# A change to a kernel

A Trainium2 kernel in raw Bass. Each change is traced through the code before it is run; then its result is given, and at the end why.

## The inputs

From the reference program:

~~~python
D_MODEL = 1024
BATCH = 1
SEQ = 256
DEPTH = 1
MLSTM_HEADS = 4
MLSTM_WIDTH = D_MODEL
MLSTM_HEAD_DIM = MLSTM_WIDTH // MLSTM_HEADS
MLSTM_CHUNK = 64
CONV_WIDTH = 4
ATTN_PATTERNS = ((128, 1), (512, 4), (2048, 16))
ATTN_GROUP_HEADS = 4
ATTN_HEAD_DIM = 128
ATTN_HEADS = ATTN_GROUP_HEADS * len(ATTN_PATTERNS)
ATTN_WIDTH = ATTN_HEADS * ATTN_HEAD_DIM
ATTN_OUT_WIDTH = ATTN_GROUP_HEADS * ATTN_HEAD_DIM
ATTN_BLOCK = 128
ALIBI_MAX_BIAS = 8.0
N_EXPERTS = 16
N_EXPERT_GROUPS = 4
EXPERTS_PER_GROUP = N_EXPERTS // N_EXPERT_GROUPS
TOP_K = 2
D_FF_EXPERT = 512
IN_SPLITS = (MLSTM_WIDTH, MLSTM_WIDTH, MLSTM_WIDTH, MLSTM_WIDTH, 2 * MLSTM_HEADS,
             ATTN_WIDTH, ATTN_WIDTH, ATTN_WIDTH, D_MODEL, D_MODEL)
IN_COLS = sum(IN_SPLITS)
EPS = 1e-6
kernel_name = "hybrid_mlstm_dilated_alibi_moe_block"
_drawn_inputs = setup_inputs
def setup_inputs(seed: int = 0) -> dict:
    key = jax.random.key(seed)
    ks = jax.random.split(key, 24)
    nrm = lambda k, shape, s: jax.random.normal(k, shape, jnp.float32) * s
    D, H = D_MODEL, MLSTM_HEADS
    i_b = nrm(ks[5], (DEPTH, H), 0.1)
    f_b = jnp.linspace(3.0, 6.0, H, dtype=jnp.float32)[None, :] + nrm(ks[6], (DEPTH, H), 0.1)
    return {
        "x": nrm(ks[0], (BATCH, SEQ, D), 1.0),
        "c": nrm(ks[1], (BATCH, D), 1.0),
        "ada_w": nrm(ks[2], (DEPTH, D, 6 * D), 0.5 * D ** -0.5),
        "ada_b": nrm(ks[3], (DEPTH, 6 * D), 0.02),
        "w_in": nrm(ks[4], (DEPTH, D, IN_COLS), D ** -0.5),
        "mlstm_conv": nrm(ks[7], (DEPTH, CONV_WIDTH, 2 * MLSTM_WIDTH), CONV_WIDTH ** -0.5),
        "mlstm_gate_b": jnp.concatenate([i_b, f_b], axis=-1),
        "mlstm_norm_g": 1.0 + nrm(ks[8], (DEPTH, MLSTM_WIDTH), 0.02),
        "w_branch_m": nrm(ks[9], (DEPTH, MLSTM_WIDTH, D), MLSTM_WIDTH ** -0.5),
        "w_branch_a": nrm(ks[10], (DEPTH, ATTN_OUT_WIDTH, D), ATTN_OUT_WIDTH ** -0.5),
        "w_out": nrm(ks[11], (DEPTH, D, D), D ** -0.5),
        "router_w": nrm(ks[12], (D, N_EXPERTS), D ** -0.5),
        "router_b": nrm(ks[13], (N_EXPERTS,), 0.01),
        "w_gate_e": nrm(ks[14], (DEPTH, N_EXPERTS, D, D_FF_EXPERT), D ** -0.5),
        "w_up_e": nrm(ks[15], (DEPTH, N_EXPERTS, D, D_FF_EXPERT), D ** -0.5),
        "w_down_e": nrm(ks[16], (DEPTH, N_EXPERTS, D_FF_EXPERT, D), D_FF_EXPERT ** -0.5),
        "norm_mix_g": 1.0 + nrm(ks[17], (DEPTH, D), 0.02),
        "norm_ffn_g": 1.0 + nrm(ks[18], (DEPTH, D), 0.02),
        "final_norm_g": 1.0 + nrm(ks[19], (D,), 0.02),
    }
def setup_inputs(seed=0):
    import zlib
    import numpy as np
    out = dict(_drawn_inputs(seed))
    spreads = {}
    factors = {'mlstm_norm_g': 8.0, 'norm_mix_g': 5.663, 'norm_ffn_g': 2.811, 'final_norm_g': 2.838}
    for name, (base, spread) in spreads.items():
        noise = np.random.default_rng([zlib.crc32(name.encode()), seed]).standard_normal(out[name].shape)
        drawn = base * np.exp(spread * noise) if base else spread * noise
        out[name] = __import__('jax').numpy.asarray(drawn.astype(out[name].dtype))
    for name, factor in factors.items():
        out[name] = (out[name] * factor).astype(out[name].dtype)
    return out
~~~

## The kernel

This version passes the check below. Parts that the changes do not touch are left out, as marked.

~~~python
import math
from contextlib import ExitStack
import concourse.bass as bass
from concourse import mybir
ALU = mybir.AluOpType
ACT = mybir.ActivationFunctionType
F32 = mybir.dt.float32
F32R = mybir.dt.float32r
I32 = mybir.dt.int32
AX_X = mybir.AxisListType.X
P = 128
D = 1024
KT = D // P
T = 256
TT = T // P
NB = 512
KB = 4
EPS = 1e-6
NEG = -1e30
MH, MD = 4, 256
AH, AD, AG = 12, 128, 3
AM = AH // AG
PATTERNS = ((128, 1), (512, 4), (2048, 16))
NE, FF = 16, 512
GROUPS, PER = 4, 4
SLOTS = 64
VISITS = T // SLOTS
RAW, RING = 4, 3
IF_AT = 4 * D
IF_N = 2 * MH
IN_GROUPS = (
    [("qk", c, True) for c in range(0, 2 * D, NB)]
    + [("vm", c, False) for c in range(2 * D, 3 * D, NB)]
    + [("qa", c, True) for c in range(IF_AT + IF_N, IF_AT + IF_N + 1536, NB)]
    + [("ka", c, True) for c in range(IF_AT + IF_N + 1536, IF_AT + IF_N + 3072, NB)]
    + [("va", c, False) for c in range(IF_AT + IF_N + 3072, IF_AT + IF_N + 4608, NB)]
    + [("o", c, False) for c in range(3 * D, 4 * D, NB)]
    + [("gm", c, True) for c in range(IF_AT + IF_N + 4608, IF_AT + IF_N + 4608 + D, NB)]
    + [("ga", c, True) for c in range(IF_AT + IF_N + 4608 + D, IF_AT + IF_N + 4608 + 2 * D, NB)]
)
GROUP_LIST = IN_GROUPS + [("bm", 0, True), ("bm", NB, True), ("ba", 0, True), ("ba", NB, True),
                          ("wo", 0, False), ("wo", NB, False)]
EARLY = 3
BLOCKS = [(_g, _h * KB, _h == 0, _h == 1) for _h in range(2) for _g in range(EARLY)]
for _g, (_kind, _c, _cm) in list(enumerate(GROUP_LIST))[EARLY:]:
    _halves = 1 if _kind == "ba" else 2
    for _h in range(_halves):
        BLOCKS.append((_g, _h * KB, _h == 0, _h == _halves - 1))
LAST_BLOCK = {g: b for b, (g, _, _, end) in enumerate(BLOCKS) if end}
NBLK = len(BLOCKS)
BLK_IN = 2 * len(IN_GROUPS)
AHEAD = RING - 1
CONV_AT = {3: (0, 0), 4: (0, 1), 5: (1, 0), 6: (1, 1), 7: (2, 0), 8: (3, 0), 9: (3, 1), 10: (2, 1)}
GATES_AT, CUMSUM_AT, GATE_T_AT, GATE_BACK_AT = 9, 11, 12, 13
SCORE_M_AT = [14 + 2 * h for h in range(MH)]
VALUE_M_AT = [15 + 2 * h for h in range(MH)]
M_SCALE_AT = 22
MASKS_AT = 24
SCORE_A_AT = [28, 31, 34, 37]
TURN_A_AT = [30, 33, 36, 39]
VALUE_A_AT = [31, 34, 37, 40]
M_OUT_AT = 35
M_TURN_AT = [BLK_IN - 2, BLK_IN - 1]
FFN_COL_AT, SHIFT_LOGIT_AT = 42, 43
BCAST_AT = {44: 0, 46: 3}
ADA_FIRST = 8
ADA_REST = 16
ADA_PE = (0, 4)
ADA_DVE = (1, 5, 2, 3, 6, 7)
ADA_AT = {s: ADA_FIRST + i for i, s in enumerate([12, 13, 14, 15, 17, 18, 19, 21, 22, 23, 25, 26, 27, 30, 33, 36])}
STREAM = ([("ada", a) for a in (0, 1, 4, 5)] + [("w", 0), ("w", 1), ("ada", 2), ("ada", 3), ("w", 2)]
          + [("ada", 6), ("ada", 7), ("w", 3)])
for _s in range(2, NBLK):
    if _s + AHEAD < NBLK:
        STREAM.append(("w", _s + AHEAD))
    if _s in ADA_AT:
        STREAM.append(("ada", ADA_AT[_s]))
POS = {item: n for n, item in enumerate(STREAM)}
CHUNKS = 8
PAIR_CHUNKS = (("gate", 0), ("up", 0), ("gate", 1), ("up", 1), ("down", 0), ("down", 1))
BODY = 8
def build(nc, A, out):
    with ExitStack() as ctx:
        base = (nc.sbuf_base + 63) // 64 * 64
        ctx.enter_context(nc.sbuf_tensor("arena", [P, (nc.sbuf_usable_end - base) // 4 - 32], F32))
        K = 1024
        def at(name, kib, shape, dt=F32):
            return nc.alloc_sbuf_tensor_at(name, shape, dt, offset=base + int(kib * K))
        small_at = [192 * K]
        def small(name, shape, dt=F32):
            n = 4
            for s in shape[1:]:
                n *= s
            t = nc.alloc_sbuf_tensor_at(name, shape, dt, offset=base + small_at[0])
            small_at[0] += (n + 31) // 32 * 32
            assert base + small_at[0] <= nc.sbuf_usable_end - 256, (name, small_at[0])
            return t
        def sem(name):
            return ctx.enter_context(nc.semaphore(name))
        raw = [at(f"raw{i}", 8 * i, [P, KB, NB]) for i in range(RAW)]
        hi = [at(f"hi{i}", 32 + 8 * i, [P, KB, NB], F32R) for i in range(RING)]
        lo = [at(f"lo{i}", 56 + 8 * i, [P, KB, NB], F32R) for i in range(RING)]
        u_hi = at("u_hi", 80, [P, KT, T], F32R)
        u_lo = at("u_lo", 88, [P, KT, T], F32R)
        hm_hi = at("hm_hi", 80, [P, KT, T], F32R)
        hm_lo = at("hm_lo", 88, [P, KT, T], F32R)
        qk_m = at("qk_m", 96, [P, 2 * KT, T])
        v_m = at("v_m", 112, [P, TT, D])
        sig_o = at("sig_o", 96, [P, TT, D])
        sig_gm = at("sig_gm", 104, [P, KT, T])
        sig_ga = at("sig_ga", 112, [P, KT, T])
        acc_a = at("acc_a", 120, [P, 2 * D])
        u_f32 = at("u_f32", 128, [P, KT, T])
        x_t = at("x_t", 136, [P, KT, T])
        q_a = at("q_a", 120, [P, AH, T])
        k_a = at("k_a", 132, [P, AH, T])
        v_a = at("v_a", 144, [P, TT, AH * AD])
        y_hi = at("y_hi", 120, [P, KT, T], F32R)
        y_lo = at("y_lo", 128, [P, KT, T], F32R)
        x_in = at("x_in", 156, [P, TT, D])
        prob = at("prob", 156, [P, 1152])
        ha_hi = at("ha_hi", 156, [P, AM, T], F32R)
        ha_lo = at("ha_lo", 160, [P, AM, T], F32R)
        h_m = at("h_m", 164, [P, TT, D])
        x_res = at("x_res", 164, [P, TT, D])
        mod = at("mod", 172, [P, 4, D])
        ha_f32 = at("ha_f32", 188, [P, AM, T])
        ring = [at(f"ring{i}", k, [P, KT * FF]) for i, k in enumerate((80, 140, 104, 0, 16, 32, 48, 64))]
        scratch = at("scratch", 96, [P, TT, D])
        x_hat = at("x_hat", 120, [P, TT, D])
        x_res_t = [at("x_res_t0", 160, [P, KB, T]), at("x_res_t1", 128, [P, KB, T])]
        squares = at("squares", 138, [P, NB])
        xe_t = at("xe_t", 128, [P, KT, 2 * SLOTS])
        y_e = at("y_e", 132, [P, D])
        he = at("he", 136, [P, FF])
        sg = at("sg", 138, [P, FF])
        rt = at("rt", 156, [P, 16, TT, NE])
        zeros = at("zeros", 158, [P, NB])
        onehot = at("onehot", 160, [P, TT, 2 * SLOTS])
        he_t = at("he_t", 161, [P, 2, FF // P, SLOTS])
        scat = [at("scat0", 176, [P, T + 2]), at("scat1", 188, [P, T + 2])]
        slot_off = at("slot_off", 178, [P, VISITS, NE])
        rw_scaled = at("rw_scaled", 179, [P, KT, NE])
        slot_tab = at("slot_tab", 189.5, [P, TT, VISITS * NE + 2])
        comb_tab = at("comb_tab", 190.25, [P, TT, VISITS * NE + 2])
        fin_g = at("fin_g", 172, [P, D])
# ... lines 147 to 163 left out
        st = small("st", [P, 40])
        chan = small("chan", [P, 3, KT])
        w_if = small("w_if", [P, KT, IF_N])
        wif = small("wif", [P, KT, 2 * IF_N], F32R)
# ... lines 168 to 179 left out
        ps = [ctx.enter_context(nc.psum_tensor(f"ps{i}", [P, 512], F32)) for i in range(8)]
# ... lines 181 to 188 left out
        pe_side, act_side, dve_side = sem("pe_side"), sem("act_side"), sem("dve_side")
# ... lines 190 to 199 left out
        def plan():
            pe, act, dve = order["pe"], order["act"], order["dve"]
            pe += ["x_t", "vec_t", "mod_col0"]
            act += ["c_silu", "x_ss", "x_sqrt", "x_up", "u_hi0"]
            dve += ["x_var", "x_norm", "vec", "chan0", "u_f32_0", "u_lo0"]
            for s in range(NBLK):
# ... lines 206 to 271 left out
        def after(eng, *events):
            for e in events:
                engine, count = where[e]
                eng.wait_ge(side_sem[engine], count)
        def event(ins, name):
            engine, count = where[name]
            made[engine] += 1
            assert made[engine] == count, (name, made[engine], count)
            ins.then_inc(side_sem[engine], 1)
        def stepper(eng, s):
            count = [0]
            def step(ins):
                count[0] += 1
                ins.then_inc(s, 1)
                eng.wait_ge(s, count[0])
            return step
        conv_order = [g for g, half in CONV_AT.values() if half == 1]
        def evac_engine(g):
            return "dve" if GROUP_LIST[g][0] in ("qk", "bm", "ba", "wo") else "act"
        def banks_of(g):
            n = g if g < EARLY else (g - EARLY) % 2
            return 2 * n, 2 * n + 1
        def evacuated(eng, g):
            e = evac_engine(g)
            groups = [x for x in range(len(GROUP_LIST)) if evac_engine(x) == e]
            if e == "dve":
                groups = conv_order + groups[len(conv_order):]
            eng.wait_ge(evac_dve if e == "dve" else evac_act, groups.index(g) + 1)
        def raw_here(eng, item):
            n = POS[item]
            eng.wait_ge(raw_loaded[n % RAW], 16 * (n // RAW + 1))
            return raw[n % RAW]
        def used_up(eng, item):
            kind, n = item
            if kind == "w":
                eng.wait_ge(lo_ready, n + 1)
            elif n in ADA_PE:
                eng.wait_ge(ada_turned, ADA_PE.index(n) + 1)
            else:
                eng.wait_ge(ada_done, ada_count(n))
        def ada_count(a):
            return ADA_DVE.index(a) + 1 if a < ADA_FIRST else a + 1 - len(ADA_PE)
        def block_source(item):
            kind, n = item
            if kind == "ada":
                c, h = n // 2, n % 2
                return A["ada_w"][0].rearrange("(p k) n -> p k n", k=KT)[:, KB * h:KB * (h + 1), c * NB:(c + 1) * NB]
            g, k0, _, _ = BLOCKS[n]
            name, c, _ = GROUP_LIST[g]
            w = {"bm": "w_branch_m", "ba": "w_branch_a", "wo": "w_out"}.get(name, "w_in")
            return A[w][0].rearrange("(k p) n -> p k n", p=P)[:, k0:k0 + KB, c:c + NB]
        def hm_bank(h, k):
            return ps[(0, 1, 4, 5)[2 * h + k // 2]][:, (k % 2) * T:(k % 2 + 1) * T]
# ... lines 325 to 343 left out
            def load_half(c, h):
                matrix, m = PAIR_CHUNKS[c % per_pair]
                w = matrices[matrix][(2 * (c // per_pair) + m) % NE].rearrange("(k p) n -> p k n", p=P)
                k = w.shape[1] // 2
                dst = ring[c % CHUNKS][:].rearrange("p (k n) -> p k n", k=2 * k)
                sp.dma_start(dst[:, h * k:(h + 1) * k, :], w[:, h * k:(h + 1) * k, :]).then_inc(ring_loaded[c % CHUNKS], 16)
            def load_chunk(c):
                load_half(c, 0)
                load_half(c, 1)
            def refill(v, js):
                for j in js:
                    matrix, m = PAIR_CHUNKS[j % per_pair]
                    n = NE * v + (2 * (j // per_pair) + m + 1)
                    if matrix == "down":
                        sp.wait_ge(down_done, n)
                        load_chunk(CHUNKS + j)
                    elif matrix == "gate":
                        for h, used in enumerate((gate_up_half, gate_up_done)):
                            sp.wait_ge(used, n)
                            load_half(CHUNKS + j, h)
                            load_half(CHUNKS + j + 1, h)
            sp.wait_ge(block_done, BLK_IN + 4)
            load_chunk(0)
            load_chunk(1)
            after(sp, "y_lo1")
            load_chunk(2)
            for n in range(2):
                used_up(sp, STREAM[-1])
                load_chunk(3 + n)
            sp.wait_ge(block_done, NBLK)
            for c in range(5, CHUNKS):
                load_chunk(c)
            after(sp, "x1_1_t1")
            sp.dma_start(fin_g[:], A["final_norm_g"].rearrange("(a n) -> a n", a=1).broadcast_to([P, D])).then_inc(fin_loaded, 16)
            per_visit = 3 * NE
            refill(0, range(per_visit - CHUNKS))
            after(sp, "many")
            again = sp.value_load(many_i[0:1, 0:1], min_val=0, max_val=1)
            with sp.If(again == 1):
                refill(0, range(per_visit - CHUNKS, per_visit))
                with sp.Fori(1, VISITS - 1) as v:
                    refill(v, range(per_visit))
                refill(VISITS - 1, range(per_visit - CHUNKS))
            for t in range(TT):
                sp.wait_ge(out_ready, t + 1)
                sp.dma_start(out[0, t * P:(t + 1) * P, :], scratch[:, t, :]).then_inc(stored, 16)
            sp.wait_ge(stored, 16 * TT)
        @block.gpsimd
        def _(pool):
            step = stepper(pool, pool_step)
            step(nc.gpsimd.memset(ones[:], 1.0))
            step(nc.gpsimd.memset(neg_tri[:], 0.0))
            nc.gpsimd.affine_select(out=ident[:], in_=neg_tri[:], compare_op=ALU.not_equal, fill=1.0, base=0,
                                    pattern=[[-1, P]], channel_multiplier=1).then_inc(consts_ready, 1)
            nc.gpsimd.affine_select(out=tri_le[:], in_=ones[:], compare_op=ALU.is_ge, fill=0.0, base=0,
                                    pattern=[[1, P]], channel_multiplier=-1).then_inc(consts_ready, 1)
            pool.wait_ge(consts_ready, 2)
            nc.gpsimd.affine_select(out=neg_tri[:], in_=neg_tri[:], compare_op=ALU.is_ge, fill=NEG, base=0,
                                    pattern=[[1, P]], channel_multiplier=-1).then_inc(consts_ready, 1)
            nc.gpsimd.iota(dist_i, pattern=[[-1, T]], base=P, channel_multiplier=1).then_inc(consts_ready, 1)
            nc.gpsimd.memset(mod[:], 0.0).then_inc(acc_zero, 1)
            after(pool, "a_prob3")
            nc.gpsimd.iota(slot_id, pattern=[[1, SLOTS]], base=0, channel_multiplier=0,
                           allow_small_or_imprecise_dtypes=True).then_inc(consts_ready, 1)
            nc.gpsimd.affine_select(out=tri_lt, in_=ones[:], compare_op=ALU.is_ge, fill=0.0, base=-1,
                                    pattern=[[1, P]], channel_multiplier=-1).then_inc(consts_ready, 1)
        @block.scalar
        def _(act):
            A_ = nc.scalar.activation
            step = stepper(act, act_step)
            def split_hi(b):
                src = raw_here(act, ("w", b))
                if b >= RING:
                    act.wait_ge(block_done, b - RING + 1)
                nc.scalar.copy(hi[b % RING][:], src[:]).then_inc(hi_ready, 1)
            act.dma_start(rows[0:64, :], A["mlstm_conv"][0].rearrange("j (c p) -> (j c) p", p=P)).then_inc(rows_loaded, 16)
            act.dma_start(rows[64:72, :], A["norm_mix_g"][0].rearrange("(c p) -> c p", p=P)).then_inc(rows_loaded, 16)
            act.dma_start(rows[72:80, :], A["mlstm_norm_g"][0].rearrange("(c p) -> c p", p=P)).then_inc(rows_loaded, 16)
            act.dma_start(rows[80:96, :], A["ada_b"][0, 0:2 * D].rearrange("(c p) -> c p", p=P)).then_inc(rows_loaded, 16)
            act.dma_start(rows[96:104, :], A["norm_ffn_g"][0].rearrange("(c p) -> c p", p=P)).then_inc(rows_loaded, 16)
            act.wait_ge(c_loaded, 16)
            event(A_(cs[:], cs[:], ACT.Silu), "c_silu")
            act.wait_ge(x_loaded, 16)
            step(A_(h_m[:, 0, :], x_in[:, 0, :], ACT.Square, accum_out=st[:, 0:1]))
            event(A_(h_m[:, 0, :], x_in[:, 1, :], ACT.Square, accum_out=st[:, 1:2]), "x_ss")
            after(act, "x_var")
            event(A_(st[:, 4:6], st[:, 2:4], ACT.Sqrt), "x_sqrt")
            act.dma_start(w_if[:], A["w_in"][0].rearrange("(k p) n -> p k n", p=P)[:, :, IF_AT:IF_AT + IF_N]).then_inc(small_loaded, 16)
            act.dma_start(gate_b[:], A["mlstm_gate_b"][0:1, :].broadcast_to([P, IF_N])).then_inc(small_loaded, 16)
            act.dma_start(rw[:], A["router_w"].rearrange("(k p) n -> p k n", p=P)).then_inc(small_loaded, 16)
            act.dma_start(rb[:], A["router_b"].rearrange("(a n) -> a n", a=1).broadcast_to([P, NE])).then_inc(small_loaded, 16)
            after(act, "x_t")
            for n in range(4):
                ins = nc.scalar.copy(x_t[:, 2 * n:2 * n + 2, :], ps[4 + n][:].rearrange("p (c t) -> p c t", c=2))
            event(ins, "x_up")
            def u_split_hi(j):
                after(act, f"chan{j}")
                for k in range(KB * j, KB * (j + 1)):
                    ins = A_(u_hi[:, k, :], x_t[:, k, :], ACT.Identity, scale=chan[:, 2, k:k + 1], bias=chan[:, 0, k:k + 1])
                event(ins, f"u_hi{j}")
            split_hi(0)
            u_split_hi(0)
            split_hi(1)
            for s in range(NBLK):
                if s + AHEAD < NBLK:
                    split_hi(s + AHEAD)
                if s == 1:
                    u_split_hi(1)
                    act.wait_ge(small_loaded, 64)
                    event(nc.scalar.copy(wif[:, :, 0:IF_N], w_if[:]), "wif_hi")
                if s in CONV_AT:
                    gq, half = CONV_AT[s]
                    act.wait_ge(block_done, LAST_BLOCK[gq] + 1)
                    for c in range(2 * half, 2 * half + 2):
                        ins = A_(qk_m[:, 4 * gq + c, :], ps[banks_of(gq)[half]][:, (c % 2) * T:(c % 2 + 1) * T], ACT.Copy,
                                 scale=vec[:, 3 * 16 + 4 * gq + c:3 * 16 + 4 * gq + c + 1])
                    event(ins, f"conv{s}")
                if s - 1 in CONV_AT and CONV_AT[s - 1][1] == 1:
                    gq = CONV_AT[s - 1][0]
                    evacuated(act, gq)
                    A_(qk_m[:, 4 * gq:4 * gq + 4, :], qk_m[:, 4 * gq:4 * gq + 4, :], ACT.Silu).then_inc(qk_ready, 1)
                g, _, _, end = BLOCKS[s]
                kind, _, _ = GROUP_LIST[g]
                if end and evac_engine(g) == "act":
                    act.wait_ge(block_done, s + 1)
                    first = min(x for x, (n, _, _) in enumerate(GROUP_LIST) if n == kind)
                    j = g - first
                    banks = banks_of(g)
                    func = ACT.Sigmoid if kind in ("o", "gm", "ga") else ACT.Copy
                    if kind == "o" and j == 0:
                        after(act, "m_val3")
                    if kind == "gm" and j == 0:
                        after(act, "m_val3")
                    if kind == "qa" and j == 0:
                        after(act, "u_lo1")
                    dst = {"vm": v_m, "va": v_a, "o": sig_o, "qa": q_a, "ka": k_a, "gm": sig_gm, "ga": sig_ga}[kind]
                    for n, bank in enumerate(banks):
                        if kind in ("vm", "va", "o"):
                            view, src = dst[:, n, j * NB:(j + 1) * NB], ps[bank][:]
                        else:
                            view = dst[:, 4 * j + 2 * n:4 * j + 2 * n + 2, :]
                            src = ps[bank][:].rearrange("p (c t) -> p c t", c=2)
                        ins = A_(view, src, func)
                    ins.then_inc(evac_act, 1)
                if s == GATES_AT:
                    after(act, "gate_abs")
                    event(A_(gm[:, m_tmp], gm[:, m_abs], ACT.Exp, scale=-1.0), "gate_exp")
                    after(act, "gate_1p")
                    event(A_(gm[:, m_abs], gm[:, m_tmp], ACT.Ln), "gate_ln")
                if s == GATE_BACK_AT:
                    after(act, "m_neg")
                    event(A_(gm[:, m_floor], gm[:, m_tmp], ACT.Exp), "floor")
                if s in SCORE_M_AT:
                    h = SCORE_M_AT.index(s)
                    after(act, f"m_log{h}")
                    event(A_(w_m, w_m, ACT.Exp), f"m_exp{h}")
                if s in VALUE_M_AT:
                    h = VALUE_M_AT.index(s)
                    after(act, f"m_val{h}")
                    for t in range(TT):
                        nc.scalar.copy(gm[:, m_den, t, h:h + 1], ps[6 + t][:, MD:MD + 1])
                        nc.scalar.copy(h_m[:, t, h * MD:(h + 1) * MD], ps[6 + t][:, 0:MD])
                        ins = A_(bias_a[:], ps[6 + t][:, 0:MD], ACT.Square, accum_out=gm[:, m_ss, t, h:h + 1])
                        if t == 0:
                            step(ins)
                    event(ins, f"m_num{h}")
                if s == M_SCALE_AT:
                    after(act, "m_var")
                    event(A_(gm[:, m_tmp], gm[:, m_abs], ACT.Sqrt), "m_sqrt")
                if s in TURN_A_AT:
                    h = TURN_A_AT.index(s)
                    after(act, f"a_turn{h}")
                    for n in range(AG):
                        ins = nc.scalar.copy(turned[:, n, :], ps[4 + n][:, 0:384])
# ... lines 518 to 594 left out
                for q in range(BODY // 2):
                    work_pair(i, q)
            after(act, "many")
            again = act.value_load(many_i[0:1, 0:1], min_val=0, max_val=1)
            with act.If(again == 1):
                with act.Fori(NE // BODY, VISITS * NE // BODY) as i:
                    for q in range(BODY // 2):
                        work_pair(i, q)
            A_(st[:, 31:32], st[:, 2:3], ACT.Sqrt)
            for t in range(TT):
                after(act, f"x2_t{t}")
                event(A_(x_hat[:, t, :], x_res[:, t, :], ACT.Square, accum_out=st[:, 16 + t:17 + t]), f"x2_ss{t}")
                after(act, f"x2_var{t}")
                event(A_(st[:, 20 + t:21 + t], st[:, 18 + t:19 + t], ACT.Sqrt), f"x2_sqrt{t}")
        @block.vector
        def _(dve):
            V = nc.vector
            step = stepper(dve, dve_step)
            ramp = rt[:, 15, 0, :]
            def split_lo(b):
                dve.wait_ge(hi_ready, b + 1)
                src = raw[POS[("w", b)] % RAW]
                V.tensor_tensor(lo[b % RING][:], src[:], hi[b % RING][:].bitcast(F32), ALU.subtract
                                ).then_inc(lo_ready, 1)
            def ada(a):
                src = raw_here(dve, ("ada", a))
                fresh = a < ADA_FIRST and (a % 2 == 0 or a - 1 in ADA_PE)
                if a % 2 and not fresh:
                    dve.wait_ge(ada_done, ada_count(a - 1))
                if a == ADA_FIRST:
                    dve.wait_ge(bias_loaded, 16)
                col = (a // 2) * NB
                dst = acc_a[:, col:col + NB] if a < ADA_FIRST else (
                    mod[:, (col - 2 * D) // D, (col % D):(col % D) + NB])
                for k in range(KB):
                    kk = KB * (a % 2) + k
                    if fresh and k == 0:
                        ins = V.tensor_scalar(dst, src[:, k, :], cs[:, kk:kk + 1], None, ALU.mult)
                    else:
                        ins = V.scalar_tensor_tensor(out=dst, in0=src[:, k, :], scalar=cs[:, kk:kk + 1], in1=dst,
                                                     op0=ALU.mult, op1=ALU.add)
                    if k < KB - 1:
                        step(ins)
                    else:
                        ins.then_inc(ada_done, 1)
            def inv_rms(ss, var, name):
                event(V.tensor_scalar(var, ss, 1.0 / D, EPS, ALU.mult, ALU.add), name)
            after(dve, "x_ss")
            inv_rms(st[:, 0:2], st[:, 2:4], "x_var")
            after(dve, "x_sqrt")
            step(V.reciprocal(st[:, 6:8], st[:, 4:6]))
            for t in range(TT):
                ins = V.tensor_scalar(x_in[:, t, :], x_in[:, t, :], st[:, 6 + t:7 + t], None, ALU.mult)
            event(ins, "x_norm")
            after(dve, "c_silu")
            def modulate(j, bank):
                if j == 0:
                    after(dve, "vec_t")
                    event(V.tensor_copy(vec[:], ps[0][:, 0:104]), "vec")
                    after(dve, "vec")
                after(dve, f"mod_col{j}")
                half = slice(KB * j, KB * (j + 1))
                step(V.tensor_tensor(chan[:, 0:2, half], ps[bank][:, 0:2 * KT].rearrange("p (a k) -> p a k", a=2)[:, :, half],
                                     vec[:, 80:96].rearrange("p (a k) -> p a k", a=2)[:, :, half], ALU.add))
                event(V.scalar_tensor_tensor(out=chan[:, 2, half], in0=chan[:, 1, half], scalar=1.0,
                                             in1=vec[:, 64 + KB * j:68 + KB * j], op0=ALU.add, op1=ALU.mult), f"chan{j}")
                after(dve, "x_up", f"chan{j}")
                for k in range(KB * j, KB * (j + 1)):
                    ins = V.tensor_scalar(u_f32[:, k, :], x_t[:, k, :], chan[:, 2, k:k + 1], chan[:, 0, k:k + 1],
                                          ALU.mult, ALU.add)
                event(ins, f"u_f32_{j}")
            def u_split_lo(j):
                after(dve, f"u_f32_{j}", f"u_hi{j}")
                half = slice(KB * j, KB * (j + 1))
                event(V.tensor_tensor(u_lo[:, half, :], u_f32[:, half, :], u_hi[:, half, :].bitcast(F32), ALU.subtract),
                      f"u_lo{j}")
            ada(1)
            ada(5)
            split_lo(0)
            modulate(0, 1)
            u_split_lo(0)
            split_lo(1)
            ada(2)
            ada(3)
            for s in range(NBLK):
                if s + AHEAD < NBLK and s != 1:
                    split_lo(s + AHEAD)
                if s == 0:
                    ada(6)
                    ada(7)
                    split_lo(EARLY)
                    modulate(1, 7)
                if s == 1:
                    u_split_lo(1)
                    after(dve, "wif_hi")
                    event(V.tensor_tensor(wif[:, :, IF_N:2 * IF_N], w_if[:], wif[:, :, 0:IF_N].bitcast(F32), ALU.subtract),
                          "wif_lo")
                if s in CONV_AT:
                    gq, half = CONV_AT[s]
                    after(dve, f"conv{s}")
                    for back in (1, 2, 3):
                        for c in range(2 * half, 2 * half + 2):
                            tap = (3 - back) * 16 + 4 * gq + c
                            src = ps[banks_of(gq)[half]][:, (c % 2) * T:(c % 2 + 1) * T]
                            dst = qk_m[:, 4 * gq + c, back:T]
                            ins = V.scalar_tensor_tensor(out=dst, in0=src[:, 0:T - back], scalar=vec[:, tap:tap + 1],
                                                         in1=dst, op0=ALU.mult, op1=ALU.add)
                        if back < 3 or half == 0:
                            step(ins)
                    if half == 1:
                        ins.then_inc(evac_dve, 1)
                g, _, _, end = BLOCKS[s]
                kind, col, _ = GROUP_LIST[g]
                banks = banks_of(g)
                if end and kind in ("bm", "ba", "wo") and s < NBLK - 1:
                    dve.wait_ge(block_done, s + 1)
                if end and kind == "bm":
                    j = col // NB
                    for n, bank in enumerate(banks):
                        view = sig_gm[:, 4 * j + 2 * n:4 * j + 2 * n + 2, :]
                        ins = V.tensor_tensor(view, ps[bank][:].rearrange("p (c t) -> p c t", c=2), view, ALU.mult)
                    ins.then_inc(evac_dve, 1)
                if end and kind == "ba":
                    j = col // NB
                    for n, bank in enumerate(banks):
                        view = sig_ga[:, 4 * j + 2 * n:4 * j + 2 * n + 2, :]
                        ins = V.tensor_tensor(view, ps[bank][:].rearrange("p (c t) -> p c t", c=2), view, ALU.mult)
                    ins.then_inc(evac_dve, 1)
                    evacuated(dve, g)
                    half = slice(KB * j, KB * (j + 1))
                    event(V.tensor_tensor(sig_gm[:, half, :], sig_gm[:, half, :], sig_ga[:, half, :], ALU.add), f"y_f32_{j}")
                    after(dve, f"y_hi{j}")
                    event(V.tensor_tensor(y_lo[:, half, :], sig_gm[:, half, :], y_hi[:, half, :].bitcast(F32), ALU.subtract),
                          f"y_lo{j}")
                if end and kind == "wo":
                    j = col // NB
                    if j == 0:
                        dve.wait_ge(x_again, 16)
                        for t in range(TT):
                            ins = V.tensor_tensor(scratch[:, t, col:col + NB], ps[banks[t]][:], mod[:, 0, col:col + NB], ALU.mult)
                        ins.then_inc(evac_dve, 1)
                        evacuated(dve, g)
                        for t in range(TT):
                            view = x_res[:, t, col:col + NB]
                            ins = V.tensor_tensor(view, view, scratch[:, t, col:col + NB], ALU.add)
                        event(ins, "x1_0")
                        V.memset(slot_tab[:, :, VISITS * NE:VISITS * NE + 2], -1.0)
                        V.memset(comb_tab[:, :, VISITS * NE:VISITS * NE + 2], 0.0)
                        for j in range(NE):
                            V.memset(ramp[:, j:j + 1], float(NE - j))
                        for v in range(VISITS):
                            V.memset(slot_off[:, v, :], -1.0 - v * SLOTS)
                        V.memset(scat[1][:], 0.0).then_inc(scat_ready, 1)
                        event(V.memset(zeros[:], 0.0), "zero")
                    else:
                        for t in range(TT):
                            if t == 0:
# ... lines 752 to 762 left out
                if s in ADA_AT:
                    ada(ADA_AT[s])
                if s == MASKS_AT:
                    dve.wait_ge(consts_ready, 4)
# ... lines 767 to 905 left out
            def one_hot_first(src3, best, key, dst3, width):
                step(V.tensor_reduce(best, src3, AX_X, ALU.max))
                for t in range(TT):
                    ins = V.scalar_tensor_tensor(out=key[:, t, :], in0=src3[:, t, :], scalar=best[:, t:t + 1],
                                                 in1=ramp[:, 0:width], op0=ALU.is_equal, op1=ALU.mult)
                step(ins)
                step(V.tensor_reduce(best, key, AX_X, ALU.max))
                for t in range(TT):
                    ins = V.tensor_scalar(dst3[:, t, :], key[:, t, :], best[:, t:t + 1], None, ALU.is_equal)
                step(ins)
# ... lines 916 to 949 left out
            def build_onehot(p):
                V.tensor_copy(w_pair[:], comb_tab[:, :, bass.ds(2 * p, 2)])
                for t in range(TT):
                    for s in range(2):
                        ins = V.tensor_scalar(onehot[:, t, s * SLOTS:(s + 1) * SLOTS], slot_id,
                                              slot_tab[:, t, bass.ds(2 * p + s, 1)], None, ALU.is_equal)
                ins.then_inc(onehot_ready, 1)
            def evacuate_slots(p, side):
                dve.wait_ge(slots_turned, p + 1)
                V.tensor_copy(scat[side][:], ps[6][:, 0:T + 2]).then_inc(scat_ready, 1)
            def weigh(n, s, side):
                dve.wait_ge(sg_ready, n + (s + 1))
                rows_s = slice(64 * s, 64 * s + 64)
                V.scalar_tensor_tensor(out=he[rows_s, :], in0=ps[4 + s][rows_s, :], scalar=scat[side][rows_s, T + s:T + s + 1],
                                       in1=sg[rows_s, :], op0=ALU.mult, op1=ALU.mult).then_inc(he_ready, 1)
            def work_pair(i, q):
                p, n = BODY // 2 * i + q, BODY * i + 2 * q
                evacuate_slots(p, q % 2)
                dve.wait_ge(scat_ready, p + 2)
                weigh(n, 0, q % 2)
                build_onehot(p + 1)
                weigh(n, 1, q % 2)
                for s in range(2):
                    dve.wait_ge(down_done, n + (s + 1))
                    for h in range(2):
                        ins = V.tensor_copy(y_e[64 * s:64 * s + 64, h * NB:(h + 1) * NB],
                                            ps[7 if s == 0 else 4][64 * h:64 * h + 64, :])
                    ins.then_inc(y_ready, 1)
            dve.wait_ge(consts_ready, 6)
            build_onehot(0)
            event(V.tensor_scalar(many_i[:, 0:1], many[:, 0:1], float(SLOTS), None, ALU.is_gt), "many")
            with dve.Fori(0, NE // BODY) as i:
                for q in range(BODY // 2):
                    work_pair(i, q)
            after(dve, "many")
            again = dve.value_load(many_i[0:1, 0:1], min_val=0, max_val=1)
            with dve.If(again == 1):
                with dve.Fori(NE // BODY, VISITS * NE // BODY) as i:
                    for q in range(BODY // 2):
                        work_pair(i, q)
            for t in range(TT):
                dve.wait_ge(moe_done, t + 1)
                for h in range(2):
                    ins = V.tensor_tensor(scratch[:, t, h * NB:(h + 1) * NB], ps[2 * t + h][:],
                                          mod[:, 3, h * NB:(h + 1) * NB], ALU.mult)
                step(ins)
                event(V.tensor_tensor(x_res[:, t, :], x_res[:, t, :], scratch[:, t, :], ALU.add), f"x2_t{t}")
            dve.wait_ge(fin_loaded, 16)
            for t in range(TT):
                after(dve, f"x2_ss{t}")
                inv_rms(st[:, 16 + t:17 + t], st[:, 18 + t:19 + t], f"x2_var{t}")
                after(dve, f"x2_sqrt{t}")
                step(V.reciprocal(st[:, 22 + t:23 + t], st[:, 20 + t:21 + t]))
                V.scalar_tensor_tensor(out=scratch[:, t, :], in0=x_res[:, t, :], scalar=st[:, 22 + t:23 + t],
                                       in1=fin_g[:], op0=ALU.mult, op1=ALU.mult).then_inc(out_ready, 1)
        @block.tensor
        def _(pe):
            mm, tr = nc.tensor.matmul, nc.tensor.transpose
            pe.wait_ge(consts_ready, 2)
            def ada_pe(a):
                src = raw_here(pe, ("ada", a))
                for c in range(KB):
                    n = (a // 2) * KB + c
                    for k in range(KB):
                        kk = KB * (a % 2) + k
                        ins = mm(ps[1][:, n:n + 1], src[:, k, c * P:(c + 1) * P], cs[:, kk:kk + 1],
                                 start=(a == 0 and c == 0 and k == 0), stop=False, skip_group_check=True)
                ins.then_inc(ada_turned, 1)
            def mod_columns(j, m, bank):
                pe.wait_ge(ada_done, ada_count((1, 5, 3, 7)[2 * j + m]))
                for c in range(KB):
                    n = KT * m + KB * j + c
                    ins = mm(ps[bank][:, n:n + 1], acc_a[:, n * P:(n + 1) * P], ones[:, 0:1],
                             start=(j == 1 and m == 0 and c == 0), stop=True, skip_group_check=True)
                if m == 1:
                    event(ins, f"mod_col{j}")
            after(pe, "c_silu")
            ada_pe(0)
            after(pe, "x_norm")
            for k in range(KT):
                for t in range(TT):
                    ins = tr(ps[4 + k // 2][:, (k % 2) * T + t * P:(k % 2) * T + (t + 1) * P],
                             x_in[:, t, k * P:(k + 1) * P], ident[:])
            event(ins, "x_t")
            pe.wait_ge(rows_loaded, 80)
            event(tr(ps[0][:, 0:104], rows[0:104, :], ident[0:104, 0:104]), "vec_t")
            mod_columns(0, 0, 1)
            ada_pe(4)
            mod_columns(0, 1, 1)
            for s, (g, k0, first, end) in enumerate(BLOCKS):
                kind, _, channel_major = GROUP_LIST[g]
                if s == 0:
                    after(pe, "u_lo0", "x_up")
                if s == EARLY:
                    after(pe, "u_lo1")
                if first and g >= EARLY:
                    evacuated(pe, g - EARLY if g < EARLY + 2 else g - 2)
                if g == 21:
                    after(pe, f"hm_lo{k0 // KB}")
                if g == 23:
                    after(pe, "ha_lo")
                if g == 25:
                    after(pe, f"y_lo{k0 // KB}")
                x_hi, x_lo = {"bm": (hm_hi, hm_lo), "ba": (ha_hi, ha_lo), "wo": (y_hi, y_lo)}.get(kind, (u_hi, u_lo))
                pe.wait_ge(lo_ready, s + 1)
                w_hi, w_lo = hi[s % RING], lo[s % RING]
                banks = banks_of(g)
                if channel_major:
                    for c in range(4):
                        dst = ps[banks[c // 2]][:, (c % 2) * T:(c % 2 + 1) * T]
                        cols = slice(c * P, (c + 1) * P)
                        for k in range(KB):
                            for n, (w, x) in enumerate(((w_hi, x_hi), (w_hi, x_lo), (w_lo, x_hi))):
                                ins = mm(dst, w[:, k, cols], x[:, k0 + k, :],
                                         start=(first and c % 2 == 0 and k == 0 and n == 0),
                                         stop=(end and k == KB - 1 and n == 2), skip_group_check=True)
                else:
                    for t in range(TT):
                        rows_t = slice(t * P, (t + 1) * P)
                        for k in range(KB):
                            for n, (w, x) in enumerate(((w_hi, x_hi), (w_hi, x_lo), (w_lo, x_hi))):
                                ins = mm(ps[banks[t]][:], x[:, k0 + k, rows_t], w[:, k, :],
                                         start=(first and k == 0 and n == 0), stop=(end and k == KB - 1 and n == 2))
                        if s == NBLK - 1 and t == 0:
                            event(ins, "wo_t0")
                ins.then_inc(block_done, 1)
                if s == EARLY - 2:
                    mod_columns(1, 0, 7)
                if s == EARLY - 1:
                    mod_columns(1, 1, 7)
                if s == GATES_AT:
                    after(pe, "wif_lo")
                    for t in range(TT):
                        at_t = t * 2 * IF_N
                        for k in range(KT):
                            mm(ps[6][:, at_t:at_t + 2 * IF_N], u_hi[:, k, t * P:(t + 1) * P], wif[:, k, :],
                               start=(k == 0), stop=(k == KT - 1), skip_group_check=True)
                            ins = mm(ps[6][:, at_t:at_t + IF_N], u_lo[:, k, t * P:(t + 1) * P], wif[:, k, 0:IF_N],
                                     start=False, stop=(k == KT - 1), skip_group_check=True)
                    event(ins, "gates")
                if s == CUMSUM_AT:
                    after(pe, "lf")
                    mm(ps[6][:, 0:MH], tri_le[:], gm[:, m_lf, 0, :], start=True, stop=True)
                    mm(ps[6][:, MH:2 * MH], ones[:], gm[:, m_lf, 0, :], start=True, stop=False)
                    event(mm(ps[6][:, MH:2 * MH], tri_le[:], gm[:, m_lf, 1, :], start=False, stop=True), "cumsum")
                if s == GATE_T_AT:
                    after(pe, "neg_g")
                    for t in range(TT):
                        ins = tr(ps[7][0:MH, t * P:(t + 1) * P], gm[:, m_ng, t, :], ident[:])
                    event(ins, "gate_t")
                if s == GATE_BACK_AT:
                    after(pe, "run_min")
                    for t in range(TT):
                        ins = tr(ps[6][:, t * MH:(t + 1) * MH], run_row[:, t * P:(t + 1) * P], ident[0:MH, 0:MH])
                    event(ins, "gate_back")
                if s in SCORE_M_AT:
                    h = SCORE_M_AT.index(s)
                    if h == 0:
                        pe.wait_ge(qk_ready, 4)
                        after(pe, "m_neg")
                        evacuated(pe, 2)
                    else:
                        after(pe, f"m_p{h - 1}")
                    mm(ps[4][:, 0:T], ident[0:MH, h:h + 1].broadcast_to([MH, P]), run_row[:], start=True, stop=True)
                    for k in range(2):
# ... lines 1115 to 1207 left out
            def logits(t, h):
                for k in range(KB):
                    ins = mm(ps[0][:, t * NE:(t + 1) * NE], x_res_t[h][:, k, t * P:(t + 1) * P], rw_scaled[:, KB * h + k, :],
                             start=(t == 0 and h == 0 and k == 0), stop=(h == 1 and k == KB - 1), skip_group_check=True)
                return ins
# ... lines 1213 to 1238 left out
            def turn_slots():
                for t in range(TT):
                    tr(ps[6][:, t * P:(t + 1) * P], onehot[:, t, :], ident[:])
                for t in range(TT):
                    ins = mm(ps[6][:, T:T + 2], onehot[:, t, :], w_pair[:, t, :], start=(t == 0), stop=(t == TT - 1))
                ins.then_inc(slots_turned, 1)
            def gather(j):
                for k in range(KB):
                    for t in range(TT):
                        ins = mm(ps[5 + 2 * j][:, k * P:(k + 1) * P], x_hat[:, t, (KB * j + k) * P:(KB * j + k + 1) * P],
                                 onehot[:, t, :], start=(t == 0), stop=(t == TT - 1))
                ins.then_inc(gathered, 1)
            def scatter(side, t):
                for h in range(2):
                    ins = mm(ps[2 * t + h][:], scat[side][:, t * P:(t + 1) * P], y_e[:, h * NB:(h + 1) * NB],
                             start=False, stop=False, skip_group_check=True)
                return ins
            def chunk(i, q, matrix, m, k):
                c = len(PAIR_CHUNKS) * q + PAIR_CHUNKS.index((matrix, m))
                pe.wait_ge(ring_loaded[c % CHUNKS], 32 * (3 * BODY // CHUNKS) * i + 32 * (c // CHUNKS + 1))
                return ring[c % CHUNKS][:].rearrange("p (k n) -> p k n", k=k)
            def gate_up(i, q, s):
                w_gate, w_up = chunk(i, q, "gate", s, KT), chunk(i, q, "up", s, KT)
                up, gate = ps[4 + s][64 * s:64 * s + 64, :], ps[4 + s][64 * (1 - s):64 * (1 - s) + 64, :]
                for k in range(KT):
                    x = xe_t[:, k, s * SLOTS:(s + 1) * SLOTS]
                    mm(gate, x, w_gate[:, k, :], start=(k == 0), stop=(k == KT - 1))
                    ins = mm(up, x, w_up[:, k, :], start=(k == 0), stop=(k == KT - 1))
                    if k == KT // 2 - 1:
                        ins.then_inc(gate_up_half, 1)
                ins.then_inc(gate_up_done, 1)
            def turn_he(n, s):
                pe.wait_ge(he_ready, n + (s + 1))
                half = slice(64 * s, 64 * s + 64)
                for k in range(FF // P):
                    ins = mm(ps[6 - s][:, k * SLOTS:(k + 1) * SLOTS], he[half, k * P:(k + 1) * P], ident[half, half],
                             start=True, stop=True)
                ins.then_inc(he_turned, 1)
            def down(i, q, n, s):
                pe.wait_ge(he_t_ready, n + (s + 1))
                w_down = chunk(i, q, "down", s, FF // P)
                for k in range(FF // P):
                    for h in range(2):
                        ins = mm(ps[7 if s == 0 else 4][64 * h:64 * h + 64, :], he_t[:, s, k, :], w_down[:, k, h * NB:(h + 1) * NB],
                                 start=(k == 0), stop=(k == FF // P - 1))
                ins.then_inc(down_done, 1)
# ... lines 1285 to 1314 left out
_INS = ["x", "c", "ada_w", "ada_b", "w_in", "mlstm_conv", "mlstm_gate_b", "mlstm_norm_g", "w_branch_m", "w_branch_a",
        "w_out", "router_w", "router_b", "w_gate_e", "w_up_e", "w_down_e", "norm_mix_g", "norm_ffn_g", "final_norm_g"]
_OUTS = [((1, 256, 1024), "float32")]
def kernel(**inputs):
# ... lines 1319 to 1324 left out
    for name in _INS:
        a = _np.ascontiguousarray(inputs[name])
        arrays[f"in_{name}_dram"] = a
        aps[name] = nc.dram_tensor(f"in_{name}_dram", a.shape, _mybir.dt.from_np(a.dtype), kind="ExternalInput").ap()
    shape, dtype = _OUTS[0]
    out = nc.dram_tensor("out_0_dram", shape, _mybir.dt.from_np(_np.dtype(dtype)), kind="ExternalOutput").ap()
# ... lines 1331 to 1334 left out
~~~

## The check

Each version is built for the chip and then run in the instruction-level simulator with its race detector on. The run must end, and the outputs must be finite and agree with the reference within bounds. A version can fail by a data race, a semaphore race, a deadlock, NaN or inf, wrong values, a read of memory that it has not written, or a refusal by the build. The simulator fills memory that was never written with NaN and refuses most reads of bytes that still belong to an earlier tile.

## Change 1, to the kernel above

~~~diff
--- before.py
+++ after.py
@@ -65,8 +65,8 @@
 BCAST_AT = {44: 0, 46: 3}
 ADA_FIRST = 8
 ADA_REST = 16
-ADA_PE = (0, 4)
-ADA_DVE = (1, 5, 2, 3, 6, 7)
+ADA_PE = (0,)
+ADA_DVE = (1, 4, 5, 2, 3, 6, 7)
 ADA_AT = {s: ADA_FIRST + i for i, s in enumerate([12, 13, 14, 15, 17, 18, 19, 21, 22, 23, 25, 26, 27, 30, 33, 36])}
 STREAM = ([("ada", a) for a in (0, 1, 4, 5)] + [("w", 0), ("w", 1), ("ada", 2), ("ada", 3), ("w", 2)]
           + [("ada", 6), ("ada", 7), ("w", 3)])
@@ -669,9 +669,10 @@
                 event(V.tensor_tensor(u_lo[:, half, :], u_f32[:, half, :], u_hi[:, half, :].bitcast(F32), ALU.subtract),
                       f"u_lo{j}")
             ada(1)
+            ada(4)
             ada(5)
+            modulate(0, 1)
             split_lo(0)
-            modulate(0, 1)
             u_split_lo(0)
             split_lo(1)
             ada(2)
@@ -1034,7 +1035,6 @@
             pe.wait_ge(rows_loaded, 80)
             event(tr(ps[0][:, 0:104], rows[0:104, :], ident[0:104, 0:104]), "vec_t")
             mod_columns(0, 0, 1)
-            ada_pe(4)
             mod_columns(0, 1, 1)
             for s, (g, k0, first, end) in enumerate(BLOCKS):
                 kind, _, channel_major = GROUP_LIST[g]
~~~

### Trace

1. Hunks.
- Hunk 1: `ADA_PE` becomes (0,), `ADA_DVE` becomes (1, 4, 5, 2, 3, 6, 7). This touches `used_up`, `ada_count`, `fresh`, and the counts of `ada_done` and `ada_turned`.
- Hunk 2: DVE gains `ada(4)`, which reads a `raw` slot and `cs` and writes `acc_a[:, 1024:1536]`. `modulate(0, 1)` moves ahead of `split_lo(0)`.
- Hunk 3: `ada_pe(4)` is removed, with its wait on `raw_loaded`, its matmuls into `ps[1]` columns 8..11 and one `ada_turned` increment.

2. Counts of `ada_done`. The DVE order is ada(1), 4, 5, 2, 3, 6, 7, matching `ADA_DVE`, so the counts are 1..7. For a >= 8, `a + 1 - len(ADA_PE)` gives 8 for a=8, where the passing code gave 7 after six DVE items. The sequence stays continuous. `mod_columns` waits `ada_count` of (1, 5, 3, 7), now 1, 3, 5, 7, each the value after that item.

3. `ada(4)` and `ada(5)`. STREAM starts ada0, ada1, ada4, ada5, so POS is 0..3. ada4 sits in `raw[2]` and waits `raw_loaded[2] >= 16`. `fresh = a < ADA_FIRST and (a % 2 == 0 or a - 1 in ADA_PE)` is true for 4, so k=0 overwrites `acc_a[:, 1024:1536]` (col = 2*512) and k=1..3 add, each behind `step`. For 5, 4 is no longer in `ADA_PE`, so it is not fresh. It waits `ada_done >= ada_count(4)` = 2 and accumulates with kk=4..7. That wait orders the read-after-write on `dst`. `cs` is covered by `after(dve, "c_silu")`. The operands have the same form as ada(6), ada(7), all in SBUF from partition 0, and the sum over kk=0..7 lands in `acc_a`.

4. Release of raw slots. `used_up` for ada4 now waits `ada_done >= 2`, which comes from the last reader of `raw[2]`. For ada0 it waits `ada_turned >= 1`, still supplied by `ada_pe(0)`. The SP loop that calls it per stream item is left out. The printed helper gives reachable values.

5. PSUM bank 1, columns 8..11. Does `mod_columns(0, 1, 1)` add onto something stale now that `ada_pe(4)` no longer writes there?
- `ada_pe(0)` has `start=(a == 0 and c == 0 and k == 0)` and an output of 128 partitions.
- The Trainium skill, PSUM — Partial Sum Buffer, states that such a matmul clears the written-bits of the whole bank on the quadrants written, and that a later matmul without the flag overwrites where the bit is clear.
- `ada_pe(0)` writes columns 0..3, and `mod_columns(0, 0, 1)` adds ada1's half to n=0..3.
- `mod_columns(0, 1, 1)` has n = 8+c = 8..11 and `start` false since j=0. No matmul has set those bits, so it overwrites.
- It reads `acc_a[:, 1024:1536]`, the full sum, after `ada_done >= 3`.
- Between the two, `vec_t` transposes into `ps[0]` and `x_t` into `ps[4..7]`, so neither touches bank 1. Bank 7 (j=1, m=1) already takes this overwrite form at n=12..15, by the same rule.
- `modulate(0, 1)` reads columns 0..3 and 8..11 after `mod_col0`, and all of them are written.

6. The reorder on DVE: can it form a cycle? `modulate(0, 1)` waits `vec_t`, `mod_col0` and `x_up`.
- PE runs ada_pe(0), x_t, vec_t, and both `mod_columns`. It needs `c_silu`, `x_norm`, `rows_loaded` and `ada_done` 1 and 3, all produced before `modulate` on DVE. None needs `lo_ready`.
- ACT gives `x_up` before `split_hi(0)`. `split_hi(0)` needs w0 in `raw[0]` (POS 4), freed by `ada_turned >= 1`.
- ACT then runs `u_split_hi(0)`, waiting on `chan0`. DVE runs `split_lo(0)`, waiting on `hi_ready >= 1`, which ACT raises earlier. `u_split_lo(0)` then waits `u_hi0`.
- Next are w1 (`raw[1]`, after `ada_done` 1), ada2 (`raw[2]`, after 2) and ada3 (`raw[3]`, after 3), then w2 in `raw[0]` after `lo_ready >= 1`, which now comes later but depends on nothing behind it.

No cycle appears.

7. Event order. `split_lo` and `ada` raise no named event, so `"vec", "chan0", "u_f32_0", "u_lo0"` keep their order and the assert in `event` holds. The rest of `plan` is left out.

8. Neighbours and overlaps.
- `split_lo(0)` now follows the `u_f32` writes. It touches `raw[0]`, `hi[0]` and `lo[0]`, which share nothing with them.
- `acc_a` spans 120..128 KiB and `u_f32` starts at 128. `q_a` overwrites `acc_a` only after `u_lo1`, which is behind `mod_col1`.
- Block 0 writes banks 0 and 1 after `u_lo0`, which follows the DVE reads of `ps[0]` and `ps[1]` through `vec` and `chan0`.
- The removed `ada_pe(4)` wait guarded only its own read of `raw[2]`.

9. Weighing. Counts, slot releases and wait chains close on printed lines, and the values are the same sum in a different order of fp32 additions. The riskiest new access is the flagless matmul of `mod_columns(0, 1, 1)` into unwritten `ps[1]` columns 8..11. It is closed by `start=(a == 0 and c == 0 and k == 0)` in `ada_pe(0)` together with the wait on `ada_done >= 3`. The version is expected to pass.

Verdict before the run: it passes the check (chance of passing: 90 in 100).

### Result

The version failed with a data race.

~~~text
RaceCondition: Single-core race (core 0)
READ(x_t_70) without proper synchronization with prior op WRITE(x_t_70) which is Activation instruction #14, but this READ is only synchronized with Activation instructions through #9.
Prior Instruction I-824 : ACT TensorCopy wait:S[pe_side]>=1 out=[dt.float32@x_t_70_set:[[2048, 128], [1, 512]]] in=[dt.float32@ps4_set:[[512, 128], [1, 512]]] 
Current Instruction I-831 : ACT Activation wait:S[dve_side]>=4 out=[dt.float32r@u_hi_59_set:[[2048, 128], [1, 256]]] in=[dt.float32@x_t_70_set:[[2048, 128], [1, 256]], dt.float32@chan_123_set:[[24, 128], [1, 1]], dt.float32@chan_123_set+16:[[24, 128], [1, 1]], 0] func=ActivationFunctionType.Identity 
~~~

## Trying a fix

The read is `u_split_hi(0)` on ACT, waiting `dve_side` >= 4, which is `chan0`. Its unsynchronized writer, Activation #14, is the first copy from `ps[4]` into `x_t`. Counting ACT's five row DMAs, #9 is `x_sqrt`; four DMAs separate it from #14. ACT never waits for its own copies. Formerly `split_lo(0)` waited `hi_ready` >= 1, raised behind the copies, before `modulate(0, 1)` raised `chan0`, so `chan0` implied them. Hunk 2's move of `modulate(0, 1)` breaks that chain: its `x_up` wait comes only after `chan0`. The repair tried here makes the reader wait for `x_up`, carried by the last copy. Waiting in `u_split_hi` serves both halves and keeps the new order; restoring the order would undo it.

~~~diff
--- before.py
+++ after.py
@@ -438,5 +438,5 @@
             event(ins, "x_up")
             def u_split_hi(j):
-                after(act, f"chan{j}")
+                after(act, "x_up", f"chan{j}")
                 for k in range(KB * j, KB * (j + 1)):
                     ins = A_(u_hi[:, k, :], x_t[:, k, :], ACT.Identity, scale=chan[:, 2, k:k + 1], bias=chan[:, 0, k:k + 1])
~~~

`x_up` is ACT's fourth side event, so waiting `act_side` >= 4 covers all four copies before any `x_t` read. The increment is issued earlier on ACT and depends on nothing behind the wait, so no cycle forms and no event count moves. The next `act_side` increment, `u_hi0`, follows the wait. The remaining risk is a left-out line that depends on the old `ada_done` total or on `split_lo(0)` coming first. A pass is likely. Chance of passing: 88 in 100.

The patched version passed the check.

The run confirms that the added wait on `x_up` closes the reported race and that no other fault appeared in the check; the patched version was not run on a chip. The patch cures the fault and keeps all of the change. ScalarE gives up starting `u_split_hi(0)` before its last `x_t` copy completes. For j=1 the wait adds nothing, since ScalarE has already passed it. In `modulate`, waiting for `x_up` ahead of the `chan{j}` event would also serve, so a wait in the reader itself is not the only repair.

## Why change 1 failed

The rule comes from the message: a read of what a compute instruction wrote must be synchronized through the writer's own number, even when one engine issues both.

Whether a chip would return wrong data is unsettled. The Trainium skill, VectorE: DVE Perf Modes, reports stale same-engine reads between consecutive VectorE ops, removed by one intervening op. Here at least three ScalarE copies intervene.

The trace in hindsight. Step 6 stopped short. It says "`modulate(0, 1)` waits `vec_t`, `mod_col0` and `x_up`" and "ACT then runs `u_split_hi(0)`, waiting on `chan0`", and tests these waits only for a cycle. It did not ask whether `chan0` lies behind `x_up`. In the printed `modulate`, the `x_up` wait follows `event(..., f"chan{j}")`, so it orders VectorE's own reads of `x_t` for `u_f32` and adds nothing to `chan0`.

For `split_lo(0)`, step 8 compared only buffers ("which share nothing with them"). It never asked what `dve.wait_ge(hi_ready, b + 1)` had ordered while it stood ahead of `chan0`. Listing the operands of `u_split_hi` would have shown `x_t`, written by ScalarE, with no wait left on any path that covers those copies.

Step 9's "wait chains close on printed lines" is therefore false for this read, and the access it named as riskiest was not the one at fault. The counts in steps 2 to 4 and the PSUM argument of step 5 hold.

To carry over. When a raw Bass change moves a signalling instruction ahead of a wait on the same engine, or removes that wait, list what that wait had ordered for every consumer of the signal. Check each consumer's reads and writes again, including reads of data that the consumer's own engine wrote.
